# A change to a kernel

A Trainium2 kernel in Tile. Each change is traced through the code before it is run; then its result is given, and at the end why.

## The inputs

From the reference program:

~~~python
D_MODEL = 1024
BATCH = 1
SEQ = 128
DEPTH = 2
DEC_BATCH = 1
DEC_SEQ = 512
PAST_LEN = 128
GRID_W = 64
HEAD_DIM = 64
D_SSM = D_MODEL // 2
SSM_GROUP_CH = 16
SSM_GROUPS = D_SSM // SSM_GROUP_CH
SSM_STATE = 64
N_HEADS_WIN = D_MODEL // (2 * HEAD_DIM)
N_KV_WIN = N_HEADS_WIN // 4
GRP_WIN = N_HEADS_WIN // N_KV_WIN
N_HEADS_GLB = D_MODEL // (2 * HEAD_DIM)
N_KV_GLB = N_HEADS_GLB // 4
GRP_GLB = N_HEADS_GLB // N_KV_GLB
D_WIN = N_HEADS_WIN * HEAD_DIM
D_KV_WIN = N_KV_WIN * HEAD_DIM
D_GLB = N_HEADS_GLB * HEAD_DIM
D_KV_GLB = N_KV_GLB * HEAD_DIM
WINDOW = 128
WIN_BLK = 128
N_SUB = 1 + 2 * WINDOW // WIN_BLK
Q_BLK = 128
ROPE_BASE = 10000.0
D_FF = 4 * D_MODEL
LN_EPS = 1e-5
RMS_EPS = 1e-6
ATTN_SCALE = HEAD_DIM ** -0.5
DEEPNORM_ALPHA = (2.0 * DEPTH) ** 0.25
DEEPNORM_BETA = (8.0 * DEPTH) ** -0.25
NEG_INF = -1e30
IN_SIZES = (D_SSM, D_WIN, D_KV_WIN, D_KV_WIN, D_GLB, D_KV_GLB, D_KV_GLB, D_MODEL, D_MODEL, D_MODEL)
N_IN = sum(IN_SIZES)
~~~

The reference program's inputs, by name, type and shape:

~~~text
x_prompt: float32 [1, 128, 1024]
x_sample: float32 [1, 512, 1024]
state_ssm: float32 [1, 2, 2, 2, 32, 64]
cache_k_win: float32 [1, 2, 128, 2, 64]
cache_v_win: float32 [1, 2, 128, 2, 64]
cache_k_glb: float32 [1, 2, 128, 2, 64]
cache_v_glb: float32 [1, 2, 128, 2, 64]
c: float32 [1, 1024]
c_ctx: float32 [1024]
w_mod: float32 [2, 1024, 6144]
b_mod: float32 [2, 6144]
w_in: float32 [2, 1024, 5120]
ssm_lam_re: float32 [2, 2, 32, 64]
ssm_lam_im: float32 [2, 2, 32, 64]
ssm_log_step: float32 [2, 2, 32]
ssm_b_re: float32 [2, 2, 32, 64, 16]
ssm_b_im: float32 [2, 2, 32, 64, 16]
ssm_c_re: float32 [2, 2, 32, 16, 64]
ssm_c_im: float32 [2, 2, 32, 16, 64]
ssm_d: float32 [2, 512]
w_glu: float32 [2, 512, 512]
sink_win: float32 [2, 8]
q_norm_glb: float32 [2, 64]
k_norm_glb: float32 [2, 64]
w_br_ssm: float32 [2, 512, 1024]
w_br_win: float32 [2, 512, 1024]
w_br_glb: float32 [2, 512, 1024]
w_out: float32 [2, 1024, 1024]
ln1_g: float32 [2, 1024]
ln1_b: float32 [2, 1024]
w_up: float32 [2, 1024, 4096]
w_down: float32 [2, 4096, 1024]
ln2_g: float32 [2, 1024]
ln2_b: float32 [2, 1024]
~~~

## The kernel

This version passes the check below. Parts that the changes do not touch are left out, as marked.

~~~python
import concourse.bass as bass
import concourse.tile as tile
from concourse import mybir
F32 = mybir.dt.float32
F32R = mybir.dt.float32r
BF = mybir.dt.bfloat16
I32 = mybir.dt.int32
AF = mybir.ActivationFunctionType
ALU = mybir.AluOpType
AX = mybir.AxisListType
PSUM = bass.MemoryType.PSUM
DRAM = bass.MemoryType.DRAM
DEPTH = 2
NT = 5
D = 1024
NCH = 84
ALPHA = (2.0 * DEPTH) ** 0.25
LN_EPS = 1e-5
# ... lines 19 to 24 stand in the diff
    V, S, G, T, SY = nc.vector, nc.scalar, nc.gpsimd, nc.tensor, nc.sync
    dbg = dbg or {}
    def ap(t, off, dims):
        return bass.AP(tensor=t.tensor, offset=t.offset + off, ap=[list(d) for d in dims])
    def bc(t, off, n):
# ... lines 30 to 33 left out
    base = tc.alloc_tile_pool(name="base", bufs=1, reuse_waits="tile")
    dram = tc.alloc_tile_pool(name="dram", bufs=1, space=DRAM)
    ps = tc.alloc_tile_pool(name="ps", bufs=1, space=PSUM)
    def bank(tag, bufs):
        return ps.tile([128, 512], F32, name="p_" + tag, tag=tag, bufs=bufs)
    mlp = [False]
    turn = [0]
    def pg():
        turn[0] += 1
        return psc() if mlp[0] and turn[0] % 5 in (1, 3, 4) else bank("g", 2)
    def psc():
        return bank("sc", 3)
    def ppt():
# ... lines 47 to 61 stand in the diff
    mh = base.tile([128, 8], F32, name="mh")
    V.memset(mh, -0.5)
    scond = base.tile([128, 8, 32], F32, name="scond")
    V.memset(scond, 0.0)
    S.activation(scond[:, :, 0:2], condT, AF.Silu)
    modc = [base.tile([128, 6, 8, 2], F32, name="modc")] * depth
    affA = [base.tile([128, 2, 8, 2], F32, name="affA")] * depth
    affB = [base.tile([128, 2, 8, 2], F32, name="affB")] * depth
    x_d = dram.tile([640, D], F32, name="x_d")
    g_d = [dram.tile([4, D], F32, name=f"g_d{l}") for l in range(depth)]
# ... lines 72 to 77 stand in the diff
    mg_d = [dram.tile([128, 32, 128], F32, name=f"mg_d{l}") for l in range(depth)]
    lam8 = [base.tile([128, 2, 2, 32], F32, name="lam8")] * depth
    wp = tc.alloc_tile_pool(name="wp", bufs=1, reuse_waits="tile")
    cnt = {"w": 0, "h": 0}
    def raw_tile(src):
        raw = wp.tile([128, 1024], F32, name="raw", tag="raw", bufs=4)
        SY.dma_start(raw, src)
        return raw
    def split(hi, lo, src, half=False):
        if half:
            S.activation(hi, src, AF.Copy, scale=0.5)
# ... lines 89 to 92 left out
    def wtile(src, K, slot=None):
        raw = raw_tile(src)
        out = []
        for i in range(2):
            if slot is not None:
                hi, lo = slot(), slot()
            else:
                hi = wp.tile([128, 512], F32R, name="whi", tag="whi", bufs=WBUFS)
                lo = wp.tile([128, 512], F32R, name="wlo", tag="wlo", bufs=WBUFS)
            cnt["w"] += 1
            split(hi, lo, raw[:, i * 512:(i + 1) * 512])
            hv, lv = (z.rearrange("p (k c) -> p k c", k=K // 2) for z in (hi, lo))
            out += [(hv[:, k], lv[:, k]) for k in range(K // 2)]
        return out
    def cols(ws, a, b):
        return [(x_[:, a:b], y_[:, a:b]) for x_, y_ in ws]
    def tok(a, t0, t1):
        if not isinstance(a, tuple):
# ... lines 111 to 124 stand in the diff
            ah, al = acts[k]
            wh, wl = ws[k]
            ah, al = (tok(z, t, t + 1)[:, 0] for z in (ah, al))
            T.matmul(out, ah, wh, start=(first and k == 0), stop=False)
            T.matmul(out, ah, wl, start=False, stop=False)
            T.matmul(out, al, wh, start=False, stop=(last and k == n - 1))
    def mods_steps(l, rounds, tmp, tmp2=None, acc=False):
        if rounds[0] == 0:
            SY.dma_start(bmodT, I["bmodT"][:, l])
        for r in rounds:
            p = None if acc else ppv()
            mrow = tmp()
            for k in range(8):
                if acc:
                    p = pg()
                ws = [raw_tile(I["w_mod"][l, r, k, h]) for h in range(2)]
                for q in range(4):
                    T.matmul(p[32 * q:32 * q + 32, :], scond[:, k, :], ws[q // 2][:, (q % 2) * 512:(q % 2) * 512 + 512],
                             start=(acc or k == 0), stop=(acc or k == 7))
                if acc and k > 0:
                    V.tensor_tensor(mrow, mrow, p, op=ALU.add)
                elif acc or k == 7:
                    S.activation(mrow, p, AF.Copy)
                if k < 7:
                    yield
            pc = pg() if acc else ppv()
            for b in range(4):
                T.transpose(pc[:, b * 128:(b + 1) * 128], mrow[:, b * 128:(b + 1) * 128], ident)
            V.tensor_tensor(modc[l][:, 2 * r:2 * r + 2].rearrange("p v (h b) c -> p (v h) b c", h=2),
                            pc.rearrange("p (b q z) -> p q b z", b=4, q=4)[:, :, :, 0:2],
                            bmodT[:, 2 * r:2 * r + 2, :].rearrange("p v (h b) -> p (v h) b", h=2).unsqueeze(3).to_broadcast([128, 4, 4, 2]),
                            op=ALU.add)
            for q in range(4):
                vec = 2 * r + q // 2
                if vec in (2, 5):
                    P = slice(32 * q, 32 * q + 2)
                    brow = (tmp2 or tmp)()
                    SY.dma_start(brow[P, :], ap(I["b_mod"], (l * 6 + vec) * 1024 + (q % 2) * 512, [[0, 2], [1, 512]]))
                    V.tensor_tensor(mrow[P, :], mrow[P, :], brow[P, :], op=ALU.add)
                    i = 0 if vec == 2 else 2
                    SY.dma_start(g_d[l][i:i + 2, (q % 2) * 512:(q % 2) * 512 + 512], mrow[P, :])
            yield
# ... lines 167 to 174 left out
        V.tensor_tensor(B, A, b.unsqueeze(2).to_broadcast([128, 8, 2]), op=ALU.mult)
        V.tensor_tensor(B, B, modc[l][:, sh], op=ALU.add)
        V.tensor_tensor(A, A, g.unsqueeze(2).to_broadcast([128, 8, 2]), op=ALU.mult)
# ... lines 178 to 180 left out
    def build_h(l, w, h, t, src, tp):
        hh, hl = h
        c = 0 if t == 0 else 1
        for half in range(2):
            p = ppt()
            for j in range(4):
                k = half * 4 + j
                T.transpose(p[:, j * 128:(j + 1) * 128], src[:, k * 128:(k + 1) * 128], ident)
            hf = tp.tile([128, 4, 128], F32, name="hf", tag="hf", bufs=2)
            for j in range(4):
                k = half * 4 + j
                a_, b_ = affA[l][:, w, k, c:c + 1], affB[l][:, w, k, c:c + 1]
                if j % 2 == 1:
                    S.activation(hf[:, j], p[:, j * 128:(j + 1) * 128], AF.Identity, scale=a_, bias=b_)
                else:
                    V.tensor_scalar(hf[:, j], p[:, j * 128:(j + 1) * 128], a_, b_, op0=ALU.mult, op1=ALU.add)
            i = 0 if t < SPLITS[0][1] else 1
            ks, ti = slice(half * 4, half * 4 + 4), t - SPLITS[i][0]
            split(hh[i][:, ks, ti], hl[i][:, ks, ti], hf)
    def hacts(h):
        return [tuple(tuple(z[:, k] for z in p) for p in h) for k in range(8)]
    def ln_stat(st):
# ... lines 203 to 206 left out
        V.tensor_copy(ve[:, 0:1], mv[:, 0:1])
        G.tensor_tensor(ve[:, 1:2], mv[:, 1:2], mh[:, 0:1], op=ALU.pow)
        return ve
    def ln_tile(z, st):
        ve = ln_stat(st)
# ... lines 212 to 218 stand in the diff
        if after is not None:
            for z in (lre, lim, lst):
                G.tensor_copy(z[:, 0:1], after)
        SY.dma_start(lre, I["lam_re"][:, l])
        SY.dma_start(lim, I["lam_im"][:, l])
        for d in range(2):
            SY.dma_start(lst[64 * d:64 * d + 64], ap(I["log_step"], (l * 2 + d) * 32, [[0, 64], [1, 32]]))
        def tt(o, a, b, op):
            V.tensor_tensor(o, a, b, op=op)
        def ts(o, a, s1, s2, o0, o1=None):
            if o1 is None:
# ... lines 230 to 233 left out
        def poly(o, r, cs):
            ts(o, r, cs[0], cs[1], ALU.mult, ALU.add)
            for c in cs[2:]:
# ... lines 237 to 278 left out
        for _ in range(2):
# ... lines 280 to 336 left out
        for b in range(8):
# ... lines 338 to 356 left out
            def row():
# ... lines 358 to 365 left out
            n1, n2 = nn[:, 0], nn[:, 1]
# ... lines 367 to 376 left out
            p = pq()
            for q in range(4):
                o = p[32 * q:32 * q + 32]
                for r_ in range(2):
                    T.matmul(o[:, 0:16], Bs[:, r_, q, 0:32], Cm[:, r_, q, :], start=(r_ == 0), stop=(r_ == 1))
                for r_ in range(2):
                    T.matmul(o[:, 16:144], Bs[:, r_, q, 16:48], ct[:, r_, q], start=(r_ == 0), stop=(r_ == 1))
            V.scalar_tensor_tensor(KK[:, b, 0:16], delta, dP[:, b:b + 1], p[:, 0:16], op0=ALU.mult, op1=ALU.add)
            S.activation(KK[:, b, 16:144], p[:, 16:144], AF.Copy)
            yield
            io = row().rearrange("p r q t o -> p r q (t o)")
            for r_ in range(2):
                tt(n1, vw(Bb, 0), ew(ei, r_), ALU.mult)
                tt(n2, vw(Bb, 1), ew(ei, 1 - r_), ALU.mult)
                tt(n1, n1, n2, ALU.add if r_ else ALU.subtract)
                p = pq()
                for q in range(4):
                    T.transpose(p[:, q * 128:(q + 1) * 128], n1[:, q].rearrange("p a b -> p (a b)"), ident)
                S.activation(io[:, r_], p.rearrange("p (a b) -> p a b", a=4), AF.Copy)
            SY.dma_start(inop_d[l][b], io)
            yield
        for q in range(4):
            SY.dma_start(ap(kk_d[l], q * 3840 + 7 * 16, [[240, 16], [4 * 3840, 8], [1, 128]]), KK[32 * q:32 * q + 16, :, 0:128])
            SY.dma_start(ap(kk_d[l], q * 3840, [[240, 16], [4 * 3840, 8], [1, 112]]), KK[32 * q + 16:32 * q + 32, :, 32:144])
        for j in range(8):
            SY.dma_start(mg_d[l][16 * j:16 * j + 16], ap(kk_d[l], (7 - j) * 16, [[240, 16], [3840, 32], [1, 128]]))
    def phase_a(l, h):
# ... lines 404 to 410 stand in the diff
        if l == 0:
            xin = tc.alloc_tile_pool(name="xin", bufs=1, reuse_waits="tile")
            SY.dma_start(bmodT, I["bmodT"][:, 0])
            xt = xin.tile([128, NT, D], F32, name="xt")
# ... lines 415 to 435 stand in the diff
                V.tensor_tensor(modc[0][:, 0:2, fs], pc[:, 0:8].rearrange("p (v b c) -> p v b c", v=2, b=2),
# ... lines 437 to 442 stand in the diff
                        p = ppt()
                        for t in range(t0, t1):
                            T.transpose(p[:, (t - t0) * 128:(t - t0 + 1) * 128], xt[:, t, k * 128:(k + 1) * 128], ident)
# ... lines 446 to 477 stand in the diff
                    S.activation(us[:, :, 19:3 + 16 * t1], v[:, :, 16:], AF.Copy)
                else:
                    S.activation(us[:, :, 3 + 16 * t0:3 + 16 * t1], v, AF.Copy)
            if ft % 2 == 1:
# ... lines 482 to 488 stand in the diff
            sp = tc.alloc_tile_pool(name=f"sp{l}", bufs=1, reuse_waits="tile")
            st = sp.tile([128, NCH, 2, 32], F32, name="st")
            segs = ((0, 18), (18, 84))
            def load_u(b):
                ub = ubuf()[:, 0:8 * NCH].rearrange("p (a b) -> p a b", a=8)
# ... lines 494 to 496 left out
                return sp.tile([128, 704], F32, name="ub", tag="ub", bufs=2)
            for b in range(8):
                if b % 2 == 0:
                    ub = load_u(b // 2)
                io = sp.tile([128, 2, 4, 128], F32, name="tab", tag="tab", bufs=3)
                SY.dma_start(io, inop_d[l][b])
                for r_ in range(2):
                    p = psc()
                    for q in range(4):
                        T.matmul(p[:, q * NCH:(q + 1) * NCH], io[:, r_, q], ub[:, (b % 2) * 4 + q], start=True, stop=True)
# ... lines 507 to 510 left out
            G.memset(st[:, 0:2], 0.0)
            G.memset(st[64:128, 18], 0.0)
# ... lines 513 to 568 left out
        def rope_apply(out, src, n, t, e, tab=None):
# ... lines 570 to 578 left out
        def ttmp():
            return qp.tile([128, 8, 64], F32, name="rt", tag="rt", bufs=2)
# ... lines 581 to 594 left out
        def kv_gemm(i, side=iter(())):
            ws = chunk("w_kv", i)
# ... lines 597 to 613 left out
        def q_gemm(i, dst, side=iter(()), cs=(0, 1)):
            for c in cs:
                ws = chunk("w_q", 2 * i + c)
                for t in range(NT):
                    p = pg()
                    mm_tm(p[:, 0:256], ws, H, t)
                    next(side, None)
                    qv = p[:, 0:256].rearrange("p (h d) -> p h d", h=4)
                    if i == 0:
                        o = dst[:, t * 512 + c * 256:t * 512 + c * 256 + 256].rearrange("p (h d) -> p h d", h=4)
                        if t == 0:
                            S.activation(o, qv, AF.Copy)
                        else:
                            rope_apply(o, qv, 4, t, RE[0])
                    else:
                        o = ttmp()
                        for j in range(4):
                            S.activation(o[:, 4 + j], qv[:, j], AF.Square, accum_out=ssq[:, t, 4 * c + j:4 * c + j + 1])
                        o = o[:, 0:4]
                        if t == 0:
                            V.tensor_tensor(o, qv, qn[:, 0:1].to_broadcast([128, 4, 64]), op=ALU.mult)
                        else:
                            rope_apply(o, qv, 4, t, RE[1], rq)
                        SY.dma_start(q_d[l][t, :, c * 256:(c + 1) * 256], o)
            if i == 1 and cs[-1] == 1:
                V.tensor_scalar(ssq, ssq, 1.0 / 64, RMS_EPS, op0=ALU.mult, op1=ALU.add)
                sv = ssq.rearrange("p a b -> p (a b)")
                G.tensor_tensor(sv, sv, mh[:, 0:1].to_broadcast([128, NT * 8]), op=ALU.pow)
        def gate(i, ft, out_fn, side=iter(())):
            ws = wtile(I["w_gate"][l, i * 8 + ft], 8)
            for t0, t1 in SPLITS:
                p = pg()
                n = (t1 - t0) * 128
# ... lines 647 to 652 stand in the diff
        dump("qw", qw[:, 0:2560])
        for _ in prep:
            pass
        kv_gemm(1)
        if l == 0:
# ... lines 658 to 660 left out
        nsink = qp.tile([128, 2, 8], F32, name="nsink")
        SY.dma_start(nsink[:, 0], bc(I["sink_win"], l * 8, 8))
        V.tensor_scalar(nsink[:, 1], nsink[:, 0], -1.0, None, op0=ALU.mult)
        def keys(i):
# ... lines 665 to 669 left out
            SY.dma_start(ck, I["cache"][l, 2 * i])
            SY.dma_start(cv, I["cache"][l, 2 * i + 1])
            KHv, KLv = (z.rearrange("p v (b n) -> p v b n", b=6) for z in (KH, KL))
            for its, dst in (([(v, b) for v in range(2) for b in (0, 5)], lambda z: z[:, :, 0:6:5]),
                             ([(0, b) for b in range(1, 5)], lambda z: z[:, 0, 1:5]),
                             ([(1, b) for b in range(1, 5)], lambda z: z[:, 1, 1:5])):
                p = ppt()
                for j, (v, b) in enumerate(its):
                    for w in range(2):
                        T.matmul(p[64 * w:64 * w + 64, j * 128:(j + 1) * 128], (ck if b == 5 else kf[i][:, b])[:, v], ident, start=True, stop=True)
                h_, l_ = dst(KHv), dst(KLv)
                pv = p.rearrange("p (b n) -> p b n", b=4) if len(h_.shape) == 3 else p.rearrange("p (v b n) -> p v b n", v=2, b=2)
# ... lines 682 to 696 left out
        def attend(i, t, qs, KH, KL, VV, y):
# ... lines 698 to 787 left out
            p = ppt()
            for j in range(4):
                T.transpose(p[:, j * 128:(j + 1) * 128], rx[:, 2 * j:2 * j + 2].rearrange("p a b -> p (a b)"), ident)
# ... lines 791 to 797 left out
        def attend_all(i, K, y):
            qs = qtile(i, 0)
            for t in range(NT):
                nxt = qtile(i, t + 1) if t + 1 < NT else None
                attend(i, t, qs, *K, y)
                qs = nxt
        atp = [tc.alloc_tile_pool(name=f"atw{l}", bufs=1, side="right", reuse_waits="tile")]
# ... lines 805 to 816 stand in the diff
            SY.dma_start(ct, ctab_d[l][b])
            p = pg()
            for q in range(4):
                o = p[:, q * NCH:(q + 1) * NCH]
                g_ = 4 * b + q
                T.matmul(o, mg[:, q], ub[:, (b % 2) * 4 + q], start=True, stop=False)
                for r_ in range(2):
                    T.matmul(o, ct[:, r_, q], st[:, :, r_, g_], start=False, stop=(r_ == 1))
# ... lines 825 to 830 left out
        fp = ppv()
        T.matmul(fp[0:64, 0:128], fin, ident, start=True, stop=True)
# ... lines 833 to 841 left out
        bp = tc.alloc_tile_pool(name=f"bp{l}", bufs=1, side="right", reuse_waits="tile")
        mt = bp.tile([128, 8, 640], F32, name="mt")
        mtv = mt.rearrange("p f (t n) -> p f t n", n=128)
        def t640(name):
            return bp.tile([128, NT, 128], F32, name=name, tag="t640", bufs=2)
        def new_act():
            a = bp.tile([128, NT, 128], F32R, name="act", tag="act", bufs=8)
            b = bp.tile([128, NT, 128], F32R, name="act", tag="act", bufs=8)
            return a, b
        def y_views(ft):
            v = yT[:, ft].rearrange("p t c -> p c t")
            return ((slice(0, 1), v[:, 1:17]), (slice(1, 5), v[:, 19:83]))
        def split_y(half):
            acts = []
            for ft in range(4):
                a, b = new_act()
                for ts_, v in y_views(ft):
                    av, bv = (z[:, ts_, :].rearrange("p a (c t) -> p (a c) t", t=8) for z in (a, b))
                    split(av, bv, v, half)
                acts.append((a, b))
            return acts
        def branch(i, acts, last=None, side=iter(()), ready={}):
            for i2 in range(4):
                ws = wtile(I["w_br"][l, i, i2], 4)
                for f in range(2):
# ... lines 867 to 873 stand in the diff
                        n = (t1 - t0) * 128
                        mm_fm(p[:, :n], cols(ws, f * 128, f * 128 + 128), acts, t0, t1)
                        next(side, None)
                        V.scalar_tensor_tensor(sg[:, t0:t1], sg[:, t0:t1], 1.0, p[:, :n].rearrange("p (t n) -> p t n", n=128), op0=ALU.add, op1=ALU.mult)
                    if i != 1:
                        G.tensor_tensor(mtv[:, ft], sg, mtv[:, ft], op=ALU.add)
                    if last is not None:
                        last(ft)
        def split_att(y):
            acts = []
            for ft in range(4):
                a, b = new_act()
                split(a, b, y[:, :, ft])
                acts.append((a, b))
            return acts
        aw = split_att(yw)
        atp[0] = tc.alloc_tile_pool(name=f"atg{l}", bufs=1, reuse_waits="tile")
        K1 = keys(1)
        yg = f10("yg")[:, 0:2560].rearrange("p (t f n) -> p t f n", t=NT, f=4)
        attend_all(1, K1, yg)
# ... lines 894 to 904 stand in the diff
                ft = 2 * i2 + f
                sg = t640("sg")
                for t0, t1 in SPLITS:
                    p = pg()
                    n = (t1 - t0) * 128
                    mm_fm(p[:, :n], cols(ws, f * 128, f * 128 + 128), ya, t0, t1)
                    S.activation(sg[:, t0:t1], p[:, :n].rearrange("p (t n) -> p t n", n=128), AF.Tanh, scale=0.5)
# ... lines 912 to 918 stand in the diff
            if ft > 3:
                ready[ft] = t640("sg")
            gate(2, ft, lambda t0, t1: ready[ft][:, t0:t1])
        for _ in mods:
            pass
# ... lines 924 to 926 left out
        def msplit(ft):
            if not m:
                m.extend(new_h())
            for i, (t0, t1) in enumerate(SPLITS):
                split(m[0][i][:, ft], m[1][i][:, ft], mtv[:, ft, t0:t1], True)
        branch(2, split_att(yg), last=msplit, ready=ready)
        dump("m", mt)
        bp.release()
        atp[0].release()
        qp.release()
        return hacts(m)
    def phase_b(l, M):
        mp = tc.alloc_tile_pool(name=f"mp{l}", bufs=1, reuse_waits="tile")
        mlp[0] = True
        def rows(*srcs, scale=None):
            r = mp.tile([128, 2, D], F32, name="rows", tag="rows", bufs=1)
            for i, (src, off) in enumerate(srcs):
                SY.dma_start(r[:, i], bc(src, off, D))
            if scale is not None:
                S.activation(r, r, AF.Copy, scale=scale)
            return r[:, 0], r[:, 1]
# ... lines 948 to 954 stand in the diff
            return r
        def wout(c, slot=None):
            return wtile(I["w_out"][l, 2 * c], 4, slot) + wtile(I["w_out"][l, 2 * c + 1], 4, slot)
        ws0 = wout(0)
        x = mp.tile([128, NT, D], F32, name="x")
        acc = mp.tile([128, NT, D], F32, name="acc")
        g1 = rows(*((g_d[l], c * D) for c in range(2)))
        if l > 0:
            rg_, rb_ = late_row(I["ln2_g"], (l - 1) * D), late_row(I["ln2_b"], (l - 1) * D)
        for t in range(NT):
# ... lines 965 to 975 stand in the diff
            V.tensor_tensor(tmp[:, t, cs], p, g[0 if t == 0 else 1][:, cs], op=ALU.mult)
            e.tensor_tensor(z[:, t, cs], z[:, t, cs], tmp[:, t, cs], op=ALU.add)
        def stats(z, t, c):
            V.bn_stats(st[t][:, c], z[:, t, c * 256:(c + 1) * 256])
        def out_part(t, c, ws, e):
            p = pg()
# ... lines 982 to 1010 stand in the diff
                              lambda: mp.tile([128, 4, 128], F32, name="hf", tag="hf", bufs=2).rearrange("p a b -> p (a b)")), s5_prep(l + 1, mp, x[:, NT - 1, D - 1:D])]
        calls = [0]
        def ahead():
            calls[0] += 1
            if nxt:
                it = nxt[calls[0] % len(nxt)]
                if next(it, it) is it:
                    nxt.remove(it)
        def up(e):
            ff = []
            for f in range(4):
                ws = wtile(I["w_up"][l, 4 * e + f], 8)
                if e > 1:
                    ahead()
                a = mp.tile([128, NT, 128], F32R, name="ff", tag="ff", bufs=16)
                b = mp.tile([128, NT, 128], F32R, name="ff", tag="ff", bufs=16)
                for t0, t1 in SPLITS:
                    p = pg()
                    n = (t1 - t0) * 128
                    mm_fm(p[:, :n], ws, h2, t0, t1)
                    r = mp.tile([128, 384], F32, name="rl", tag="rl", bufs=2)
# ... lines 1032 to 1035 left out
                ff.append((a, b))
            return ff
        def down_ws(e, c, slot=None):
            return wtile(I["w_down"][l, e * 4 + c], 4, slot)
        def down(e, ff):
            for c in range(4):
                ws = down_ws(e, c)
                ahead()
                cs = slice(c * 256, (c + 1) * 256)
                for t0, t1 in ((0, 2), (2, 4), (4, 5)):
                    p = pg()
                    for t in range(t0, t1):
                        mm_tm(p[:, (t - t0) * 256:(t - t0 + 1) * 256], ws, ff, t)
                    pv = p[:, :(t1 - t0) * 256].rearrange("p (t n) -> p t n", n=256)
                    if e == 0:
                        S.activation(acc[:, t0:t1, cs], pv, AF.Copy)
                    elif e < 6:
                        V.tensor_tensor(acc[:, t0:t1, cs], acc[:, t0:t1, cs], pv, op=ALU.add)
                    else:
# ... lines 1055 to 1060 stand in the diff
                for t in range(NT):
                    for cs in (slice(0, 512), slice(512, 1024)):
                        G.tensor_tensor(acc[:, t, cs], acc[:, t, cs], g2[0 if t == 0 else 1][:, cs], op=ALU.mult)
                        G.tensor_tensor(acc[:, t, cs], acc[:, t, cs], x[:, t, cs], op=ALU.add)
            nf = up(e)
            down(e - 1, ff)
            ff = nf
        for it in nxt:
            for _ in it:
                pass
# ... lines 1071 to 1077 stand in the diff
            rg_, rb_ = rr[:, 0], rr[:, 1]
            SY.dma_start(rg_, bc(I["ln2_g"], l * D, D))
            SY.dma_start(rb_, bc(I["ln2_b"], l * D, D))
        for t in range(NT):
            for c in range(4):
                p = pg()
                mm_tm(p[:, 0:256], ws[c], ff, t)
                gated(acc, p[:, 0:256], g2, t, c, V if c == 3 else G, x)
                stats(acc, t, c)
            if l + 1 < depth:
                ln_tile(acc[:, t], st[t])
                if hn is None:
                    hn = new_h()
                build_h(l + 1, 0, hn, t, acc[:, t], mp)
                SY.dma_start(x_d[t * 128:(t + 1) * 128, :], acc[:, t])
            else:
                ve = ln_stat(st[t])
                o = O["xp"] if t == 0 else O["xs"][(t - 1) * 128:t * 128, :]
                for cs in (slice(0, 512), slice(512, 1024)):
                    z = acc[:, t, cs]
                    if cs.start and t < NT - 1:
                        V.scalar_tensor_tensor(ve[:, 2:3], ve[:, 0:1], -1.0, ve[:, 1:2], op0=ALU.mult, op1=ALU.mult)
                        S.activation(z, z, AF.Identity, scale=ve[:, 1:2], bias=ve[:, 2:3])
                        G.tensor_tensor(z, z, rg_[:, cs], op=ALU.mult)
                        G.tensor_tensor(z, z, rb_[:, cs], op=ALU.add)
                        SY.dma_start(o[:, cs], z)
                        continue
                    V.scalar_tensor_tensor(z, z, ve[:, 0:1], rg_[:, cs], op0=ALU.subtract, op1=ALU.mult)
                    V.scalar_tensor_tensor(z, z, ve[:, 1:2], rb_[:, cs], op0=ALU.mult, op1=ALU.add)
# ... lines 1107 to 1116 left out
def pack(inp):
# ... lines 1118 to 1131 left out
    A["w_u"] = tiles_ft(w, 0, 512)
    A["w_q"] = tiles_k4(np.concatenate([w[:, :, 512:1024], w[:, :, 1280:1792]], axis=2), 0, 1024)
    A["w_kv"] = tiles_k4(np.concatenate([w[:, :, 1024:1280], w[:, :, 1792:2048]], axis=2), 0, 512)
    A["w_gate"] = tiles_ft(w, 2048, 5120)
# ... lines 1136 to 1161 left out
    tok = np.arange(512)
# ... lines 1163 to 1174 left out
def kernel(**inputs):
# ... lines 1176 to 1180 left out
    arrays, I, O = {}, {}, {}
    for name, a in packed.items():
        arrays[f"in_{name}_dram"] = a
        I[name] = nc.dram_tensor(f"in_{name}_dram", a.shape, mybir.dt.from_np(a.dtype), kind="ExternalInput").ap()
    for i, (name, shape) in enumerate(_OUTS):
        O[name] = nc.dram_tensor(f"out_{i}_dram", shape, F32, kind="ExternalOutput").ap()
# ... lines 1187 to 1192 left out
~~~

## The check

Each version is built for the chip and then run in the instruction-level simulator with its race detector on. The run must end, and the outputs must be finite and agree with the reference within bounds. A version can fail by a data race, a semaphore race, a deadlock, NaN or inf, wrong values, a read of memory that it has not written, or a refusal by the build. The simulator fills memory that was never written with NaN and refuses most reads of bytes that still belong to an earlier tile. Tile gives a tile its slot at its first write; tiles of one tag take their slots in the order in which the code first writes them, while other ready work may be reordered; a deadlock over slots is found when the kernel is built. The race detector takes semaphore waits and drains, with what follows from them, as order. Queue order serves between TensorE's matmuls and transposes, except in the row-tile case below; on another engine it does not order a compute instruction's write after an earlier compute instruction's read, whatever the distance. It also counts as data races, when nothing orders them, two engines on one PSUM bank and 32-partition quadrant, reads included; two matmuls from different row tiles of one tiling mode into one bank and quadrant; and two Pool instructions in which different Q7 cores both read or both write the same 16 partitions, the cores being counted from each operand's start partition. A wait on an engine's compute instruction covers its earlier compute instructions. Most reads of SBUF or PSUM bytes last written under another tensor's name are refused, padding included.

## Change 1, to the kernel above

~~~diff
--- before.py
+++ after.py
@@ -19,6 +19,10 @@
 RMS_EPS = 1e-6
 SCALE = 64 ** -0.5
 WBUFS = 4
+AHEAD = ((0, 0, 4, 2, 4, 1), (1, 0, 1, 2, 4, 1))
+UA = 3
+PREP = (0, 4)
+AFF = 0
 SPLITS = ((0, 3), (3, 5))
 def net(tc, I, O, depth=DEPTH, dbg=None):
     nc = tc.nc
@@ -47,15 +51,19 @@
         return bank("pt", 2)
     def ppv():
         return bank("pv", 1)
-    def const(name, shape, dt=F32):
-        t = base.tile(shape, dt, name=name)
-        SY.dma_start(t, I[name])
+    late = []
+    def const(name, shape, later=False):
+        t = base.tile(shape, F32, name=name)
+        if later:
+            late.append((t, name))
+        else:
+            SY.dma_start(t, I[name])
         return t
     ident = const("ident", [128, 128])
     condT = const("condT", [128, 8, 2])
     bmodT = base.tile([128, 6, 8], F32, name="bmodT")
-    lnT = const("lnT", [128, DEPTH, 4, 8])
-    rope = const("rope", [128, 4, 3, 32])
+    lnT = const("lnT", [128, DEPTH, 4, 8], True)
+    rope = const("rope", [128, 4, 3, 32], True)
     identb = base.tile([128, 128], BF, name="identb")
     V.tensor_copy(identb, ident)
     maskb = base.tile([128, 2, 128], BF, name="maskb")
@@ -72,6 +80,7 @@
     u_d = [dram.tile([4, 128, 8, NCH], F32, name=f"u_d{l}") for l in range(depth)]
     y_d = [dram.tile([512, 8, NCH], F32, name=f"y_d{l}") for l in range(depth)]
     q_d = [dram.tile([NT, 128, 512], F32, name=f"q_d{l}") for l in range(depth)]
+    s_d = [dram.tile([2, 8, 128, NT * 128], F32, name=f"s_d{l}") for l in range(depth)]
     inop_d = [dram.tile([8, 128, 1024], F32, name=f"inop_d{l}") for l in range(depth)]
     ctab_d = [dram.tile([8, 128, 1024], F32, name=f"ctab_d{l}") for l in range(depth)]
     kk_d = [dram.tile([32, 16, 240], F32, name=f"kk_d{l}") for l in range(depth)]
@@ -111,14 +120,14 @@
             return a[:, t0:t1, :]
         i = 0 if t0 < SPLITS[0][1] else 1
         return a[i][:, t0 - SPLITS[i][0]:t1 - SPLITS[i][0], :]
-    def mm_fm(out, ws, acts, t0, t1):
+    def mm_fm(out, ws, acts, t0, t1, ks=None, first=True, last=True):
         n = len(acts)
-        for k in range(n):
+        for k in ks or range(n):
             ah, al = acts[k]
             wh, wl = ws[k]
-            T.matmul(out, wh, tok(ah, t0, t1), start=(k == 0), stop=False)
+            T.matmul(out, wh, tok(ah, t0, t1), start=(first and k == 0), stop=False)
             T.matmul(out, wh, tok(al, t0, t1), start=False, stop=False)
-            T.matmul(out, wl, tok(ah, t0, t1), start=False, stop=(k == n - 1))
+            T.matmul(out, wl, tok(ah, t0, t1), start=False, stop=(last and k == n - 1))
     def mm_tm(out, ws, acts, t, first=True, last=True):
         n = len(acts)
         for k in range(n):
@@ -212,7 +221,7 @@
         V.scalar_tensor_tensor(ve[:, 2:3], ve[:, 0:1], -1.0, ve[:, 1:2], op0=ALU.mult, op1=ALU.mult)
         S.activation(z, z, AF.Identity, scale=ve[:, 1:2], bias=ve[:, 2:3])
     def s5_prep(l, pp, after=None):
-        pq = ppt if l else psc
+        pq = ppt
         def t32(name, n=1):
             return pp.tile([128, 32] if n == 1 else [128, n, 32], F32, name=f"{name}_{l}")
         lre, lim, lst = t32("lre"), t32("lim"), t32("lst")
@@ -404,7 +413,6 @@
         if l == 0:
             pp0 = tc.alloc_tile_pool(name="prep", bufs=1, side="right", reuse_waits="tile")
             prep = s5_prep(0, pp0)
-            next(prep)
         qp = tc.alloc_tile_pool(name=f"qp{l}", bufs=1, reuse_waits="tile")
         def f10(name):
             return qp.tile([128, 4 * 8 * NCH], F32, name=name, tag="F10", bufs=2)
@@ -415,21 +423,20 @@
             sel = xin.tile([128, 2], F32, name="sel")
             V.reduce_sum(sel, ident.rearrange("p (q z) -> p z q", q=4)[:, 0:2], axis=AX.X)
             h = new_h()
-            for g_ in range(4):
-                p = pg()
+            H = hacts(h)
+            ua, uz = [psc() for _ in range(UA)], [pg() for _ in range((UA + 1) // 2)]
+            uacc = [(ua[f], uz[f // 2][:, f % 2 * 256:]) for f in range(UA)]
+            def mods0(g_):
+                p = ppv()
                 for k2 in range(4):
                     wv = raw_tile(I["w_mod0"][g_, k2]).rearrange("p (k c) -> p k c", k=2)
                     for j in range(2):
                         k = 2 * k2 + j
                         q = k % 4
                         T.matmul(p[32 * q:32 * q + 32, :], scond[:, k, :], wv[:, j], start=(k < 4), stop=(k >= 4))
-                    if g_ == 0:
-                        if k2 == 3:
-                            for t in range(NT):
-                                SY.dma_start(xt[:, t], I["x"][t * 128:(t + 1) * 128, :])
-                mrow = xin.tile([128, 512], F32, name="mtmp", tag="mtmp", bufs=2)
+                mrow = xin.tile([128, 512], F32, name="mtmp", tag="mtmp", bufs=1)
                 S.activation(mrow, p, AF.Copy)
-                pc = pg()
+                pc = ppv()
                 for b in range(4):
                     T.matmul(pc[:, 2 * b:2 * b + 2], mrow[:, b * 128:(b + 1) * 128], sel, start=True, stop=True)
                 fs = slice(2 * g_, 2 * g_ + 2)
@@ -437,6 +444,16 @@
                                 bmodT[:, 0:2, fs].unsqueeze(3).to_broadcast([128, 2, 2, 2]), op=ALU.add)
                 V.tensor_scalar(affA[0][:, 0, fs], modc[0][:, 1, fs], 1.0, None, op0=ALU.add)
                 V.tensor_copy(affB[0][:, 0, fs], modc[0][:, 0, fs])
+            mods0(0)
+            next(prep)
+            for t_, n in late:
+                SY.dma_start(t_, I[n])
+            for t in range(NT):
+                SY.dma_start(xt[:, t], I["x"][t * 128:(t + 1) * 128, :])
+            uw = [wtile(I["w_u"][0, f], 8, lambda: xin.tile([128, 512], F32R, name="uw", tag="uw", bufs=4 * UA)) for f in range(UA)]
+            for g_ in range(4):
+                if g_ < 3:
+                    mods0(g_ + 1)
                 for k in range(2 * g_, 2 * g_ + 2):
                     hf = xin.tile([128, NT, 128], F32, name="hf", tag="hf", bufs=2)
                     for t0, t1 in ((2, 5), (0, 2)):
@@ -446,32 +463,38 @@
                         for c, u0, u1 in ((0, 0, 1), (1, 1, 2)) if t0 == 0 else ((1, 2, 5),):
                             src = p[:, (u0 - t0) * 128:(u1 - t0) * 128].rearrange("p (t n) -> p t n", n=128)
                             a_, b_ = affA[0][:, 0, k, c:c + 1], affB[0][:, 0, k, c:c + 1]
-                            if u1 == 5:
+                            if u1 == 5 or AFF:
                                 S.activation(hf[:, u0:u1], src, AF.Identity, scale=a_, bias=b_)
                             else:
                                 V.tensor_scalar(hf[:, u0:u1], src, a_, b_, op0=ALU.mult, op1=ALU.add)
                     for i, (t0, t1) in enumerate(SPLITS):
                         split(h[0][i][:, k], h[1][i][:, k], hf[:, t0:t1])
-                for _ in range(4):
-                    next(prep, None)
+                for f in range(UA):
+                    for i, (t0, t1) in enumerate(SPLITS):
+                        mm_fm(uacc[f][i][:, 0:(t1 - t0) * 128], uw[f], H, t0, t1, range(2 * g_, 2 * g_ + 2),
+                              first=(i == 0 or f % 2 == 0), last=(i == 0 or f % 2 == 1 or f == UA - 1))
+                if g_ < 3:
+                    for _ in range(PREP[0]):
+                        next(prep, None)
             mf = xin.tile([128, 2, 128], F32, name="mf")
             SY.dma_start(mf, I["maskf"])
             V.tensor_copy(maskb, mf)
             xin.release()
-        H = hacts(h)
         if l > 0:
             prep = iter(())
+            H, uacc = hacts(h), []
         uall = f10("us").rearrange("p (f j c) -> p f j c", f=4, j=8)
         for ft in range(4):
-            ws = wtile(I["w_u"][l, ft], 8)
+            ws = wtile(I["w_u"][l, ft], 8) if ft >= len(uacc) else None
             us = uall[:, ft]
             for c in (0, 17, 83):
                 n = 2 if c == 17 else 1
                 G.memset(us[:, :, c:c + n], 0.0)
-            for t0, t1 in SPLITS:
-                p = pg()
+            for i, (t0, t1) in enumerate(SPLITS):
                 n = (t1 - t0) * 128
-                mm_fm(p[:, :n], ws, H, t0, t1)
+                p = uacc[ft][i] if ws is None else pg()
+                if ws is not None:
+                    mm_fm(p[:, :n], ws, H, t0, t1)
                 v = p[:, :n].rearrange("p (c j) -> p j c", j=8)
                 if t0 == 0:
                     S.activation(us[:, :, 1:17], v[:, :, 0:16], AF.Copy)
@@ -482,7 +505,7 @@
                 for g_ in range(8):
                     SY.dma_start(ap(u_d[l], (ft - 1) * 128 * 8 * NCH + g_ * NCH, [[8 * NCH, 16], [128 * NCH, 16], [1, NCH]]),
                                  uall[16 * g_:16 * g_ + 16, ft - 1:ft + 1].rearrange("p f j c -> p (f j) c"))
-            for _ in range(3):
+            for _ in range(PREP[1]):
                 next(prep, None)
         dump("u", u_d[l])
         def s5_states():
@@ -647,6 +670,17 @@
                 mm_fm(p[:, :n], ws, H, t0, t1)
                 next(side, None)
                 S.activation(out_fn(t0, t1), p[:, :n].rearrange("p (t n) -> p t n", n=128), AF.Tanh, scale=0.5)
+        def gates_ahead(i, fts):
+            for ft in fts:
+                ws = wtile(I["w_gate"][l, i * 8 + ft], 8)
+                for t0, t1 in SPLITS:
+                    p = pg()
+                    n = (t1 - t0) * 128
+                    mm_fm(p[:, :n], ws, H, t0, t1)
+                    z = qp.tile([128, 384], F32, name="gt", tag="gt", bufs=1)[:, 0:n]
+                    S.activation(z, p[:, :n], AF.Tanh, scale=0.5)
+                    SY.dma_start(s_d[l][i, ft, :, t0 * 128:t1 * 128], z)
+                    yield
         qw = f10("qw")
         kv_gemm(0, prep)
         q_gemm(0, qw, prep)
@@ -805,12 +839,21 @@
         yw = qw[:, 0:2560].rearrange("p (t f n) -> p t f n", t=NT, f=4)
         attend_all(0, keys(0), yw)
         dump("yw", qw[:, 0:2560])
-        q_gemm(1, None)
+        ga = gates_ahead(1, range(sum(AHEAD[l][:4])))
+        def fill(n):
+            for _ in range(2 * n):
+                next(ga, None)
+        for c in range(2):
+            fill(AHEAD[l][c])
+            q_gemm(1, None, cs=(c,))
+        fill(AHEAD[l][2])
         sp, st, fin, load_u = s5
         ysl = f10("ys").rearrange("p (g c) -> p g c", c=NCH)
         for b in range(8):
             if b % 2 == 0:
                 ub = load_u(b // 2)
+                if b > 0:
+                    fill(1)
             mg = sp.tile([128, 4, 128], F32, name="mg", bufs=2)
             SY.dma_start(mg, mg_d[l][:, 4 * b:4 * b + 4])
             ct = sp.tile([128, 2, 4, 128], F32, name="tab", tag="tab", bufs=3)
@@ -867,7 +910,9 @@
                     ft = 2 * i2 + f
                     pre = i == 1 or ft in ready
                     sg = mtv[:, ft] if i == 1 else ready[ft] if pre else t640("sg")
-                    if not pre:
+                    if i == 0 and ft < sum(AHEAD[l][4:]):
+                        SY.dma_start(sg.rearrange("p t n -> p (t n)"), s_d[l][0, ft])
+                    elif not pre:
                         gate(i, ft, lambda t0, t1: sg[:, t0:t1])
                     for t0, t1 in SPLITS:
                         p = pg()
@@ -894,11 +939,17 @@
         dump("yg", yg)
         S.activation(yT, yT, AF.Gelu_apprx_tanh)
         dump("yT", yT)
-        mods = mods_steps(0, (1, 2), lambda: bp.tile([128, 512], F32, name="mtmp", tag="mtmp", bufs=2), acc=True) if l == 0 else iter(())
-        for ft in range(8):
+        mods = mods_steps(0, (1, 2), lambda: bp.tile([128, 512], F32, name="mtmp", tag="mtmp", bufs=1),
+                          lambda: t640("br").rearrange("p t n -> p (t n)")[:, 0:512], acc=True) if l == 0 else iter(())
+        n1 = sum(AHEAD[l][:4])
+        for ft in range(n1):
+            SY.dma_start(mt[:, ft], s_d[l][1, ft])
+        for ft in range(n1, 8):
             gate(1, ft, lambda t0, t1: mtv[:, ft, t0:t1])
         branch(1, aw, side=mods)
         ya = split_y(False)
+        for _ in gates_ahead(0, range(AHEAD[l][4])):
+            pass
         for i2 in range(2):
             ws = wtile(I["w_glu"][l, i2], 4)
             for f in range(2):
@@ -912,7 +963,10 @@
                 for ts_, v in y_views(ft):
                     V.scalar_tensor_tensor(v, sg[:, ts_, :].rearrange("p a (c t) -> p (a c) t", t=8), 1.0, v, op0=ALU.add, op1=ALU.mult)
         dump("ya", yT)
-        branch(0, split_y(True), side=mods)
+        ya = split_y(True)
+        for _ in gates_ahead(0, range(AHEAD[l][4], sum(AHEAD[l][4:]))):
+            pass
+        branch(0, ya, side=mods)
         gg = f10("gg")[:, 0:2560].rearrange("p (f t n) -> p f t n", f=4, t=NT)
         ready = {ft: gg[:, ft] for ft in range(4)}
         for ft in range(6):
@@ -948,7 +1002,7 @@
         def slot():
             return mp.tile([128, NT, 128], F32R, name="ff", tag="ff", bufs=16).rearrange("p t n -> p (t n)")[:, 0:512]
         def late_row(src, off):
-            r = [mp.tile([128, 640], F32, name="ffr", tag="ff", bufs=16)[:, 0:512] for _ in range(2)]
+            r = [mp.tile([128, 512], F32, name="lrow", tag="lrow", bufs=4) for _ in range(2)]
             for i, z in enumerate(r):
                 SY.dma_start(z, bc(src, off + 512 * i, 512))
                 S.activation(z, z, AF.Copy, scale=ALPHA)
@@ -965,11 +1019,13 @@
             SY.dma_start(x[:, t], (I["x"] if l == 0 else x_d)[t * 128:(t + 1) * 128, :])
             if l == 0:
                 S.activation(x[:, t], x[:, t], AF.Copy, scale=ALPHA)
+        GADD = ((G, G, V), (V, V, V))
+        RES = (V, V, G, G)
         def residual(t, c):
             if l > 0:
                 cs = slice(c * 256, (c + 1) * 256)
                 for r, op in ((rg_, ALU.mult), (rb_, ALU.add)):
-                    G.tensor_tensor(x[:, t, cs], x[:, t, cs], r[c // 2][:, c % 2 * 256:c % 2 * 256 + 256], op=op)
+                    RES[c].tensor_tensor(x[:, t, cs], x[:, t, cs], r[c // 2][:, c % 2 * 256:c % 2 * 256 + 256], op=op)
         st = [mp.tile([128, 4, 6], F32, name=f"bst{t}") for t in range(NT)]
         def gated(z, p, g, t, c, e, tmp):
             cs = slice(c * 256, (c + 1) * 256)
@@ -982,29 +1038,22 @@
             mm_tm(p[:, 0:256], ws, M, t)
             gated(x, p[:, 0:256], g1, t, c, e, acc)
             stats(x, t, c)
-        for c in range(2):
-            ws = ws0 if c == 0 else wout(c)
-            for t in range(NT):
+        for t in range(NT):
+            residual(t, 0)
+            out_part(t, 0, ws0, G)
+        for t in range(NT):
+            for c in range(1, 4):
                 residual(t, c)
-                out_part(t, c, ws, G)
-        for t in range(NT):
-            for c in (2, 3):
-                residual(t, c)
-        wl = (wout(2), wout(3, slot))
+        wl = (wout(1), wout(2, slot), wout(3, slot))
         h = None
         for t in range(NT):
-            for c in (2, 3):
-                out_part(t, c, wl[c - 2], V)
+            for c in range(1, 4):
+                out_part(t, c, wl[c - 1], GADD[l][c - 1])
             ln_tile(x[:, t], st[t])
             if h is None:
                 h = new_h()
             build_h(l, 1, h, t, x[:, t], mp)
         h2 = hacts(h)
-        rg_, rb_ = rows((I["ln1_g"], l * D), (I["ln1_b"], l * D), scale=ALPHA)
-        for t in range(NT):
-            for cs in (slice(0, 512), slice(512, 1024)):
-                G.tensor_tensor(x[:, t, cs], x[:, t, cs], rg_[:, cs], op=ALU.mult)
-                G.tensor_tensor(x[:, t, cs], x[:, t, cs], rb_[:, cs], op=ALU.add)
         nxt = []
         if l + 1 < depth:
             nxt = [mods_steps(l + 1, range(3), lambda: mp.tile([128, 512], F32, name="mtmp", tag="mtmp", bufs=1),
@@ -1055,6 +1104,11 @@
                         for t in range(t0, t1):
                             gated(acc, pv[:, t - t0], g2, t, c, G, x)
         ff = up(0)
+        rg_, rb_ = rows((I["ln1_g"], l * D), (I["ln1_b"], l * D), scale=ALPHA)
+        for t in range(NT):
+            for cs in (slice(0, 512), slice(512, 1024)):
+                G.tensor_tensor(x[:, t, cs], x[:, t, cs], rg_[:, cs], op=ALU.mult)
+                G.tensor_tensor(x[:, t, cs], x[:, t, cs], rb_[:, cs], op=ALU.add)
         for e in range(1, 8):
             if e == 7:
                 g2 = rows(*((g_d[l], (2 + c) * D) for c in range(2)))
@@ -1071,7 +1125,13 @@
         if l + 1 < depth:
             for w in range(2):
                 affine(l + 1, w)
-        ws = [down_ws(7, c, None if c < 2 else slot) for c in range(4)]
+        spare = []
+        def slot2():
+            if not spare:
+                r = mp.tile([128, D], F32R, name="rw", tag="row", bufs=3)
+                spare.extend((r[:, 0:512], r[:, 512:1024]))
+            return spare.pop(0)
+        ws = [down_ws(7, c, (None, slot2 if l + 1 < depth else None, slot, slot)[c]) for c in range(4)]
         hn = None
         if l + 1 == depth:
             rr = mp.tile([128, 2, D], F32, name="rr")
~~~

### Trace

1. Diff, in order.
 - Constants `AHEAD`, `UA=3`, `PREP`, `AFF`.
 - `const` may defer its DMA: `lnT`, `rope`.
 - New DRAM `s_d` [2,8,128,640] per layer.
 - `mm_fm` gains `ks`, `first`, `last`.
 - `s5_prep` takes tag pt for both layers; its first `next` moves.
 - Layer 0 start: `mods0` on tag pv, `uw` (12 tiles), PSUM accumulators `uacc` on sc and g, `mtmp` 2 to 1.
 - u loop reads `uacc` for ft 0..2; prep stepped 4 per ft.
 - `gates_ahead`, tag gt in `qp`; `fill`; `q_gemm(1)` split by c.
 - `branch(0)` reads `s_d`; `mods` brow moves to t640, bp's `mtmp` 2 to 1.
 - Phase b: `lrow` tag, `RES`, `GADD`, reordered out loop, ln1 scaling moved, `slot2` on tag row.

2. Deferred constants. `ident` and `condT` still load at once. `lnT` and `rope` are written by `for t_, n in late: SY.dma_start(t_, I[n])`, after `mods0(0)` and one `next(prep)`. The printed part of `mods0` reads `scond`, `sel`, `bmodT`, `modc` only, all written earlier. Layer 0's first affine is built from `modc` without `lnT`. Rope readers such as those of `q_gemm` and `kv_gemm` come later. The printed lines of `s5_prep` name neither. Closed by the position of the loop.

3. PSUM slots in the opening. Tags: g 2, sc 3, pt 2, pv 1, eight banks. `ua` takes three sc, `uz` takes (3+1)//2 = 2 g (`mlp[0]` is False, so `pg` gives g). Both tags are full until the u loop. Does anything between ask for g or sc? `mods0` uses `ppv()` twice: `p` is read by `S.activation(mrow, p)` before `pc` is written, so one buffer serves. Transposes use `ppt`; prep uses `pq = ppt`. In the u loop ft 0,1,2 take `uacc`, and ft 3 calls `pg()` after uz[0]'s readers at ft 0 and 1. No instruction before those readers needs a full tag, so no cycle.

4. Shared bank uz[0]: f=0 in columns 0:256, f=1 in 256:512. Trip g_=0, ks = 0,1. f=0,i=1: `first` True, k=0 starts and clears the bank's bits. f=1,i=1: `first` = (False or 1%2==0) = False, so no start; its bits are clear and the first write overwrites, as the Trainium skill's PSUM page states for a second group with disjoint columns. Its second matmul adds. Could f=0 start again? At g_=1, ks = 2,3 and `k == 0` is false; no later start. Middle and last trips add only; k=7 of f=1 carries stop, f=0's half carries none, and that page says stop has no observable effect on hardware. Could f=1's first matmul be issued ahead of f=0's start? f=0's weights come first from the same tag uw and both need the same h slices; Tile orders TensorE instructions on one bank by queue. Values hold.

5. A drain by ScalarE of uz[0][:, 0:256] while TensorE writes the other half? All matmuls on the bank are coded before the u loop, and two engines on one bank are serialised within a tensor. No conflict.

6. `uw`: each `wtile(...,8,slot)` calls slot 4 times, 3 weights make 12, bufs = 4*UA = 12. Views: 512 = 4 × 128, 8 k in all. `H = hacts(h)` only slices; the splits for k = 2g_, 2g_+1 precede the matmuls. xin grows by 24576 − 2048 = 22528 bytes; prep and h sizes are left out, so no total can be formed.

7. Prep count: 1 + 4×4 = 17 steps before the sides of kv_gemm(0) and q_gemm(0); `for _ in prep: pass` drains the rest before the tables are read. Order is complete.

8. `gates_ahead`: two yields per ft. Layer 0: n1 = 0+0+4+2 = 6, 12 steps; fills 0, 0, 8, then 2 each at b = 2,4,6 = 14 ≥ 12. Layer 1: n1 = 4, 8 steps; 2+0+2+6 = 10. All written before `SY.dma_start(mt[:, ft], s_d[l][1, ft])`; columns 0:384 and 384:640 cover 640. For i=0: ranges 0..3 and 4, both run before `branch(0)`, which reads ft < 5. z's unwritten tail is not read, since `[:, 0:n]` is used on both sides. gates 6,7 (or 4..7) fill the rest of mt.

9. t640 has two buffers. Suspicion: does `mods` ask for "br" while `ready[4]` and `ready[5]` hold both? Nexts needed: rounds 1 and 2, each 7 yields for k<7 plus one at the end, 16. `branch(1)` gives 4×2×2 = 16 nexts, and the 16th reaches the end of round 2. There sg is `mtv`, so both t640 slots are free for brow. The later loops find `mods` spent. brow is written and read on the same partitions P. `mrow` needs one mtmp per round; round 2 waits for round 1's DMAs, which precede it. Closed by the count.

10. `q_gemm(1, None, cs=(c,))`: the tail runs only when cs[-1] is 1, once, after all eight ssq columns. Sound.

11. Phase b. wout(1) takes 4 whi and 4 wlo after ws0's readers; wout(2), wout(3) take 8 ff each, 16 of 16. late_row now uses lrow, 2+2 = 4 of 4, so ff is not overdrawn. `residual` for all c precedes out_part for that c; column 0 is done in its own loop. RES on V or G: SBUF operands only, both legal. GADD's e adds SBUF tiles; the PSUM read stays on V.

12. Moved ln1 scaling: rows has bufs 1; g1's last readers are the out_parts, coded before. up(0) reads h2, not x. `after` in s5_prep reads x at the first `ahead`, in up(2) or down(0), after the scaling. x is next added at e=7. Correct.

13. `slot2`: two tiles [128,1024] serve four slots, halves each written by split before use. Prep's generators are drained before. That tag row has 3 buffers of this size in mp rests on left-out line 357; the `io` rearrange implies 2×4×128 = 1024 elements. Layer 1 passes None, so whi serves 4 of 4.

14. Weighing: no printed line gives a fault. The riskiest new access is f=1's unstarted accumulation in uz[0], closed by f=0's single start at k=0 before it. Left over are xin's space and the row tag. The forecast is a pass.

Verdict before the run: it passes the check (chance of passing: 77 in 100).

### Result

The version passed the check.

## Why change 1 passed

A near version deadlocked:

~~~text
DeadlockException: Deadlock detected!
Tile mg_4258 (needed by I-4259, InstDMACopy from kernel.py::848) is waiting for a slot of tag 'mg' (without tag= or offset=, a tile's tag is its name) of pool 'sp0' (bufs=2); all of that tag's slots are held by mg_4154, mg_4172.
Tile whi_3548 (needed by I-3550, InstActivation from kernel.py::95) is waiting for a slot of tag 'whi' (without tag= or offset=, a tile's tag is its name) of pool 'wp' (bufs=4); all of that tag's slots are held by whi_3503, whi_3507, whi_3513, whi_3517.
[cut]
~~~

From that version to this one (the hunks that bear on the fault; 17 others are left out):

~~~diff
--- before.py
+++ after.py
@@ -20,7 +20,8 @@
 SCALE = 64 ** -0.5
 WBUFS = 4
-AHEAD = ((3, 1, 2, 4, 1), (1, 0, 3, 4, 1))
+AHEAD = ((0, 0, 4, 2, 4, 1), (1, 0, 1, 2, 4, 1))
 UA = 3
-PREP = (1, 4)
+PREP = (0, 4)
+AFF = 0
 SPLITS = ((0, 3), (3, 5))
 def net(tc, I, O, depth=DEPTH, dbg=None):
@@ -832,9 +840,12 @@
         attend_all(0, keys(0), yw)
         dump("yw", qw[:, 0:2560])
-        q_gemm(1, None, gates_ahead(1, range(AHEAD[l][0])))
-        n1 = sum(AHEAD[l][:3])
-        for _ in gates_ahead(1, range(AHEAD[l][0], sum(AHEAD[l][:2]))):
-            pass
-        back = gates_ahead(1, range(sum(AHEAD[l][:2]), n1))
+        ga = gates_ahead(1, range(sum(AHEAD[l][:4])))
+        def fill(n):
+            for _ in range(2 * n):
+                next(ga, None)
+        for c in range(2):
+            fill(AHEAD[l][c])
+            q_gemm(1, None, cs=(c,))
+        fill(AHEAD[l][2])
         sp, st, fin, load_u = s5
         ysl = f10("ys").rearrange("p (g c) -> p g c", c=NCH)
~~~

The likeliest place to break is the weight tag: `whi` and `wlo` have `WBUFS = 4` slots, and work for `gates_ahead` is now placed around `q_gemm(1)`. One `w_q` chunk feeds `mm_tm(p[:, 0:256], ws, H, t)` with eight k of 256 columns, 2048 columns, so four `whi` tiles of 512. They stay in use until t = 4.

The passing version calls `q_gemm(1, None, cs=(c,))` with an empty `side` and runs `fill(...)` before each call and after the last. A gate's `wtile` is thus coded outside a chunk's t loop, before its weights or after its last matmul. `fill` makes `2 * n` steps, so each gate is also complete.

The near version passed `gates_ahead(1, range(AHEAD[l][0]))`, with `AHEAD[0][0]` = 3, as `side`. The first `next(side, None)`, after t = 0, asked for a fifth `whi`. The message fits: whi_3548 waits while 3503, 3507, 3513 and 3517 hold the slots. Likely the cycle closes through tag g: the gate's `pg()` is coded before those of the remaining t, and tiles of one tag are first written in code order. The remaining chunk matmuls then cannot run, so the slots stay held. mg_4258 is likely a downstream wait.

The rule (slots, code order) comes from the check's text and the message. The message does not name the g tiles.

The trace in hindsight. The deciding risk was not closed: step 8 counts the `fill` steps but not which weights are live where they stand, and step 10 looks only at `ssq`. Nothing in the trace asks whether a gate's `wtile` falls inside a chunk's t loop.

The recounts hold: 17 prep steps, 14 and 10 fill steps against 12 and 8, 16 `mods` steps, 16 `ff` slots, two `row` tiles for four slots. Step 12 leaves the first `ahead` open; it is in `down(0)`, since `up(1)` skips it.

One detail is false: step 13 calls line 357 left out, but that line is the printed `def row():`; the left-out body begins at line 358.

Steps 6 and 13 rested on left-out lines for xin's space and tag row; steps 2, 3 and 7 on left-out parts of `s5_prep`. The pass settles the space, the row tag and the shared bank in the simulator; the chip is not run.

To carry over. When a generator that takes weight tiles is stepped inside a loop whose own weights fill the same tag, check that its first write comes after the last matmul on those weights, and whether a shared PSUM tag fixes the order of the two.
